# Key-remainder storage and full-height correction matmuls in both attention stages, with the DMA scratch reservation resized

A Trainium2 kernel in raw Bass, reviewed for correctness before it was run.

## The reference

~~~python
import math
import jax, jax.numpy as jnp
from jax import lax
import numpy as np
D_MODEL = 1024
BATCH = 1
SEQ = 512
DEPTH = 1
CHUNK = 64
Q_BLOCK = 128
PLE_DIM = 256
D_MIX = D_MODEL
D_ATTN = D_MIX // 2
D_CONV = D_MIX - D_ATTN
N_HEADS_A = 4
HEAD_DIM_V = D_ATTN // N_HEADS_A
HEAD_DIM_QK = HEAD_DIM_V // 2
CONV_WIDTH = 3
N_IN_PARTS = 8
D_IN = 4 * D_ATTN + 4 * D_CONV
EPS = 1e-6
SUBLN_EPS = 1e-5
def rms_norm(x, gain, eps=EPS):
    xf = x.astype(jnp.float32)
    y = xf * lax.rsqrt(jnp.mean(xf * xf, axis=-1, keepdims=True) + eps)
    return (y * gain.astype(jnp.float32)).astype(x.dtype)
def alibi_slopes(n_heads):
    return jnp.exp2(-8.0 * jnp.arange(1, n_heads + 1, dtype=jnp.float32) / n_heads)
def diff_attention(q, k, v, lam, slopes):
    seq = q.shape[1]
    scale = HEAD_DIM_QK ** -0.5
    outs = []
    for q0 in range(0, seq, Q_BLOCK):
        k_end = q0 + Q_BLOCK
        t = jnp.arange(q0, k_end)
        s = jnp.arange(k_end)
        scores = jnp.einsum('bqhmd,bkhmd->bhmqk', q[:, q0:k_end], k[:, :k_end]).astype(jnp.float32) * scale
        dist = jnp.abs(t[:, None] - s[None, :]).astype(jnp.float32)
        allowed = (s[None, :] // CHUNK) <= (t[:, None] // CHUNK)
        bias = jnp.where(allowed[None], -slopes[:, None, None] * dist[None], -jnp.inf)
        probs = jax.nn.softmax(scores + bias[None, :, None], axis=-1)
        weights = probs[:, :, 0] - lam * probs[:, :, 1]
        outs.append(jnp.einsum('bhqk,bkhd->bqhd', weights.astype(v.dtype), v[:, :k_end]))
    return jnp.concatenate(outs, axis=1)
def first_inputs(seed: int = 0) -> dict:
    key = jax.random.key(seed)
    ks = jax.random.split(key, 16)
    f32 = jnp.float32
    x = jax.random.normal(ks[0], (BATCH, SEQ, D_MODEL), f32)
    p = jax.random.normal(ks[1], (DEPTH, BATCH, SEQ, PLE_DIM), f32)
    pre_norm_gain = 1.0 + 0.02 * jax.random.normal(ks[2], (DEPTH, D_MODEL), f32)
    w_in = jax.random.normal(ks[3], (DEPTH, D_MODEL, D_IN), f32) * D_MODEL ** -0.5
    lambda_q1 = 0.1 * jax.random.normal(ks[4], (DEPTH, HEAD_DIM_QK), f32)
    lambda_k1 = 0.1 * jax.random.normal(ks[5], (DEPTH, HEAD_DIM_QK), f32)
    lambda_q2 = 0.1 * jax.random.normal(ks[6], (DEPTH, HEAD_DIM_QK), f32)
    lambda_k2 = 0.1 * jax.random.normal(ks[7], (DEPTH, HEAD_DIM_QK), f32)
    subln_gain = 1.0 + 0.02 * jax.random.normal(ks[8], (DEPTH, HEAD_DIM_V), f32)
    conv_w = jax.random.normal(ks[9], (DEPTH, CONV_WIDTH, D_CONV), f32) * CONV_WIDTH ** -0.5
    w_out = jax.random.normal(ks[10], (DEPTH, D_MIX, D_MODEL), f32) * D_MIX ** -0.5
    post_norm_gain = 1.0 + 0.02 * jax.random.normal(ks[11], (DEPTH, D_MODEL), f32)
    w_ple_proj = jax.random.normal(ks[12], (DEPTH, PLE_DIM, D_MODEL), f32) * PLE_DIM ** -0.5
    ple_norm_gain = 1.0 + 0.02 * jax.random.normal(ks[13], (DEPTH, D_MODEL), f32)
    w_ple_gate = jax.random.normal(ks[14], (DEPTH, D_MODEL, D_MODEL), f32) * D_MODEL ** -0.5
    return {"x": x, "p": p, "pre_norm_gain": pre_norm_gain, "w_in": w_in,
            "lambda_q1": lambda_q1, "lambda_k1": lambda_k1, "lambda_q2": lambda_q2,
            "lambda_k2": lambda_k2, "subln_gain": subln_gain, "conv_w": conv_w,
            "w_out": w_out, "post_norm_gain": post_norm_gain, "w_ple_proj": w_ple_proj,
            "ple_norm_gain": ple_norm_gain, "w_ple_gate": w_ple_gate}
def first_block(x, p, pre_norm_gain, w_in, lambda_q1, lambda_k1, lambda_q2, lambda_k2,
              subln_gain, conv_w, w_out, post_norm_gain, w_ple_proj, ple_norm_gain, w_ple_gate):
    bsz, seq, _ = x.shape
    slopes = alibi_slopes(N_HEADS_A)
    for i in range(DEPTH):
        lambda_init = 0.8 - 0.6 * math.exp(-0.3 * i)
        h = rms_norm(x, pre_norm_gain[i])
        proj = h @ w_in[i]
        q, k, v, z_a, b_gate, c_gate, u, z_c = jnp.split(proj, N_IN_PARTS, axis=-1)
        q = q.reshape(bsz, seq, N_HEADS_A, 2, HEAD_DIM_QK)
        k = k.reshape(bsz, seq, N_HEADS_A, 2, HEAD_DIM_QK)
        v = v.reshape(bsz, seq, N_HEADS_A, HEAD_DIM_V)
        lam = (jnp.exp(jnp.sum((lambda_q1[i] * lambda_k1[i]).astype(jnp.float32)))
               - jnp.exp(jnp.sum((lambda_q2[i] * lambda_k2[i]).astype(jnp.float32)))
               + lambda_init)
        attn = diff_attention(q, k, v, lam, slopes)
        attn = rms_norm(attn, subln_gain[i], SUBLN_EPS) * (1.0 - lambda_init)
        attn = attn.reshape(bsz, seq, D_ATTN) * jax.nn.silu(z_a)
        g = c_gate * u
        g_pad = jnp.pad(g, ((0, 0), (CONV_WIDTH - 1, 0), (0, 0)))
        conv = conv_w[i, 0] * g_pad[:, 0:seq]
        for j in range(1, CONV_WIDTH):
            conv = conv + conv_w[i, j] * g_pad[:, j:j + seq]
        conv_out = b_gate * conv * jax.nn.silu(z_c)
        mixed = jnp.concatenate([attn, conv_out], axis=-1) @ w_out[i]
        x = x + rms_norm(mixed, post_norm_gain[i])
        e = rms_norm(p[i] @ w_ple_proj[i], ple_norm_gain[i])
        x = x + jax.nn.sigmoid(x @ w_ple_gate[i]) * e
    return x
DEPTH_2 = 2
N_A_LAYERS = DEPTH_2 // 2
N_B_LAYERS = DEPTH_2 - N_A_LAYERS
CHUNK_2 = 128
A_WIDTH = 2 * D_MODEL
A_GROUPS = 8
A_GROUP_CH = A_WIDTH // A_GROUPS
HEAD_DIM = 64
N_Q_HEADS = D_MODEL // HEAD_DIM
N_KV_HEADS = 4
Q_PER_KV = N_Q_HEADS // N_KV_HEADS
B_WIDTH = N_Q_HEADS * HEAD_DIM
KV_WIDTH = N_KV_HEADS * HEAD_DIM
WINDOW = 128
BLOCK = 128
def rms_norm_2(x, g):
    xf = x.astype(jnp.float32)
    y = xf * lax.rsqrt(jnp.mean(xf * xf, axis=-1, keepdims=True) + EPS)
    return (y * g.astype(jnp.float32)).astype(x.dtype)
def layer_norm(x, g, b):
    xf = x.astype(jnp.float32)
    mu = jnp.mean(xf, axis=-1, keepdims=True)
    var = jnp.mean(jnp.square(xf - mu), axis=-1, keepdims=True)
    y = (xf - mu) * lax.rsqrt(var + EPS)
    return (y * g.astype(jnp.float32) + b.astype(jnp.float32)).astype(x.dtype)
def alibi_slopes_2(n_heads):
    return jnp.asarray(np.array([2.0 ** (-8.0 * (h + 1) / n_heads) for h in range(n_heads)], dtype=np.float32))
def gmlp_mixer(h, w_in, ln_g, ln_b, w_s, b_s, w_out):
    bsz, s_len, _ = h.shape
    u, v, z = jnp.split(h @ w_in, 3, axis=-1)
    u = jax.nn.gelu(u)
    v = layer_norm(jax.nn.gelu(v), ln_g, ln_b)
    n_chunks = s_len // CHUNK_2
    v = v.reshape(bsz, n_chunks, CHUNK_2, A_GROUPS, A_GROUP_CH)
    causal = jnp.tril(jnp.ones((CHUNK_2, CHUNK_2), dtype=bool))
    w_causal = jnp.where(causal[None], w_s, 0.0).astype(v.dtype)
    s = jnp.einsum('gts,bnsgc->bntgc', w_causal, v) + b_s.T[:, :, None].astype(v.dtype)
    s = s.reshape(bsz, s_len, A_WIDTH)
    y = u * s * jax.nn.silu(z)
    return y @ w_out
def swa_mixer(h, k, v, w_in, sinks, w_out):
    bsz, s_len, _ = h.shape
    q, z = jnp.split(h @ w_in, 2, axis=-1)
    q = q * (HEAD_DIM ** -0.5)
    n_blocks = s_len // BLOCK
    q_blocks = q.reshape(bsz, n_blocks, BLOCK, N_KV_HEADS, Q_PER_KV, HEAD_DIM).transpose(1, 0, 2, 3, 4, 5)
    pad = jnp.zeros((bsz, BLOCK, N_KV_HEADS, HEAD_DIM), k.dtype)
    k_pad = jnp.concatenate([pad, k], axis=1)
    v_pad = jnp.concatenate([pad, v], axis=1)
    r = jnp.arange(BLOCK)[:, None]
    c = jnp.arange(2 * BLOCK)[None, :]
    dist = BLOCK + r - c
    in_window = (dist >= 0) & (dist < WINDOW)
    slopes = alibi_slopes_2(N_Q_HEADS).reshape(N_KV_HEADS, Q_PER_KV)
    alibi = -slopes[:, :, None, None] * dist.astype(jnp.float32)
    sink = sinks.astype(jnp.float32).reshape(N_KV_HEADS, Q_PER_KV)[None, :, :, None]
    def block_fn(args):
        i, qb = args
        start = i * BLOCK
        kb = lax.dynamic_slice_in_dim(k_pad, start, 2 * BLOCK, axis=1)
        vb = lax.dynamic_slice_in_dim(v_pad, start, 2 * BLOCK, axis=1)
        logits = jnp.einsum('btkgd,bskd->bkgts', qb, kb).astype(jnp.float32) + alibi
        valid = in_window & ((start - BLOCK + c) >= 0)
        logits = jnp.where(valid, logits, -jnp.inf)
        m = jnp.maximum(jnp.max(logits, axis=-1), sink)
        p = jnp.exp(logits - m[..., None])
        denom = jnp.sum(p, axis=-1) + jnp.exp(sink - m)
        o = jnp.einsum('bkgts,bskd->btkgd', p.astype(vb.dtype), vb).astype(jnp.float32)
        o = o / denom.transpose(0, 3, 1, 2)[..., None]
        return o.astype(h.dtype)
    out = lax.map(block_fn, (jnp.arange(n_blocks), q_blocks))
    out = out.transpose(1, 0, 2, 3, 4, 5).reshape(bsz, s_len, B_WIDTH)
    y = out * jax.nn.silu(z)
    return y @ w_out
def second_inputs(seed: int = 0) -> dict:
    key = jax.random.key(seed)
    ks = jax.random.split(key, 20)
    f32 = jnp.float32
    nrm = lambda k, shape, scale: jax.random.normal(k, shape, f32) * scale
    x = jax.random.normal(ks[0], (BATCH, SEQ, D_MODEL), f32)
    a_w_in = nrm(ks[1], (N_A_LAYERS, D_MODEL, 3 * A_WIDTH), D_MODEL ** -0.5)
    a_ln_g = 1.0 + nrm(ks[2], (N_A_LAYERS, A_WIDTH), 0.05)
    a_ln_b = nrm(ks[3], (N_A_LAYERS, A_WIDTH), 0.02)
    a_w_s = nrm(ks[4], (N_A_LAYERS, A_GROUPS, CHUNK_2, CHUNK_2), CHUNK_2 ** -0.5)
    a_b_s = 1.0 + nrm(ks[5], (N_A_LAYERS, A_GROUPS, CHUNK_2), 0.1)
    a_w_out = nrm(ks[6], (N_A_LAYERS, A_WIDTH, D_MODEL), A_WIDTH ** -0.5)
    a_pre_g = 1.0 + nrm(ks[7], (N_A_LAYERS, D_MODEL), 0.05)
    a_post_g = 1.0 + nrm(ks[8], (N_A_LAYERS, D_MODEL), 0.05)
    kv_norm_g = 1.0 + nrm(ks[9], (D_MODEL,), 0.05)
    w_k = nrm(ks[10], (D_MODEL, KV_WIDTH), D_MODEL ** -0.5)
    w_v = nrm(ks[11], (D_MODEL, KV_WIDTH), D_MODEL ** -0.5)
    b_w_in = nrm(ks[12], (N_B_LAYERS, D_MODEL, 2 * B_WIDTH), D_MODEL ** -0.5)
    b_sinks = nrm(ks[13], (N_B_LAYERS, N_Q_HEADS), 0.5)
    b_w_out = nrm(ks[14], (N_B_LAYERS, B_WIDTH, D_MODEL), B_WIDTH ** -0.5)
    b_pre_g = 1.0 + nrm(ks[15], (N_B_LAYERS, D_MODEL), 0.05)
    b_post_g = 1.0 + nrm(ks[16], (N_B_LAYERS, D_MODEL), 0.05)
    return {"x": x, "a_w_in": a_w_in, "a_ln_g": a_ln_g, "a_ln_b": a_ln_b, "a_w_s": a_w_s,
            "a_b_s": a_b_s, "a_w_out": a_w_out, "a_pre_g": a_pre_g, "a_post_g": a_post_g,
            "kv_norm_g": kv_norm_g, "w_k": w_k, "w_v": w_v, "b_w_in": b_w_in, "b_sinks": b_sinks,
            "b_w_out": b_w_out, "b_pre_g": b_pre_g, "b_post_g": b_post_g}
def second_block(x, a_w_in, a_ln_g, a_ln_b, a_w_s, a_b_s, a_w_out, a_pre_g, a_post_g,
              kv_norm_g, w_k, w_v, b_w_in, b_sinks, b_w_out, b_pre_g, b_post_g):
    bsz, s_len, _ = x.shape
    h = x
    k_shared = None
    v_shared = None
    for layer in range(DEPTH_2):
        if layer < N_A_LAYERS:
            i = layer
            y = gmlp_mixer(rms_norm_2(h, a_pre_g[i]), a_w_in[i], a_ln_g[i], a_ln_b[i],
                           a_w_s[i], a_b_s[i], a_w_out[i])
            h = h + rms_norm_2(y, a_post_g[i])
            if layer == N_A_LAYERS - 1:
                kv_in = rms_norm_2(h, kv_norm_g)
                k_shared = (kv_in @ w_k).reshape(bsz, s_len, N_KV_HEADS, HEAD_DIM)
                v_shared = (kv_in @ w_v).reshape(bsz, s_len, N_KV_HEADS, HEAD_DIM)
        else:
            j = layer - N_A_LAYERS
            y = swa_mixer(rms_norm_2(h, b_pre_g[j]), k_shared, v_shared,
                          b_w_in[j], b_sinks[j], b_w_out[j])
            h = h + rms_norm_2(y, b_post_g[j])
    return h
def setup_inputs(seed=0):
    out = dict(first_inputs(seed))
    for name, value in second_inputs(seed + 1).items():
        if name != "x":
            out[name + "_2"] = value
    return out
def reference(
    x, p, pre_norm_gain, w_in, lambda_q1, lambda_k1, lambda_q2, lambda_k2, subln_gain, conv_w,
    w_out, post_norm_gain, w_ple_proj, ple_norm_gain, w_ple_gate, a_w_in_2, a_ln_g_2, a_ln_b_2,
    a_w_s_2, a_b_s_2, a_w_out_2, a_pre_g_2, a_post_g_2, kv_norm_g_2, w_k_2, w_v_2, b_w_in_2,
    b_sinks_2, b_w_out_2, b_pre_g_2, b_post_g_2,
):
    x = first_block(
        x, p, pre_norm_gain, w_in, lambda_q1, lambda_k1, lambda_q2, lambda_k2, subln_gain,
        conv_w, w_out, post_norm_gain, w_ple_proj, ple_norm_gain, w_ple_gate,
    )
    return second_block(
        x, a_w_in_2, a_ln_g_2, a_ln_b_2, a_w_s_2, a_b_s_2, a_w_out_2, a_pre_g_2, a_post_g_2,
        kv_norm_g_2, w_k_2, w_v_2, b_w_in_2, b_sinks_2, b_w_out_2, b_pre_g_2, b_post_g_2,
    )
_drawn_inputs = setup_inputs
def setup_inputs(seed=0):
    import zlib
    import numpy as np
    out = dict(_drawn_inputs(seed))
    spreads = {}
    factors = {'lambda_k1': 2.773,
     'lambda_q2': 2.922,
     'subln_gain': 13.305,
     'post_norm_gain': 8.912,
     'ple_norm_gain': 17.183,
     'a_ln_g_2': 17.826,
     'a_ln_b_2': 42.163,
     'a_b_s_2': 4.994,
     'a_pre_g_2': 2.682,
     'a_post_g_2': 4.545,
     'kv_norm_g_2': 3.906,
     'b_sinks_2': 30.096,
     'b_pre_g_2': 4.098,
     'b_post_g_2': 17.644}
    for name, (base, spread) in spreads.items():
        noise = np.random.default_rng([zlib.crc32(name.encode()), seed]).standard_normal(out[name].shape)
        drawn = base * np.exp(spread * noise) if base else spread * noise
        out[name] = __import__('jax').numpy.asarray(drawn.astype(out[name].dtype))
    for name, factor in factors.items():
        out[name] = (out[name] * factor).astype(out[name].dtype)
    return out
~~~

## The kernel before

This version passed the check below.

Parts that the change does not touch are left out, as marked.

~~~python
import math
from contextlib import ExitStack
import concourse.bass as bass
from concourse import mybir
P = 128
S = 512
T = S // P
D = 1024
KD = D // P
HALF = 512
NH1, DV1, DQK1 = 4, 128, 64
LAM_INIT = 0.8 - 0.6 * math.exp(0.0)
AW = 2048
KA = AW // P
NG = 8
NQ, NKV, DH = 16, 4, 64
PLE = 256
EPS, SUBLN_EPS = 1e-6, 1e-5
MASKED = 1e30
SLOPE1 = [2.0 ** (-8.0 * (h + 1) / NH1) for h in range(NH1)]
SLOPE2 = [2.0 ** (-8.0 * (h + 1) / NQ) for h in range(NQ)]
UNIT = 2048
RAW = UNIT // 2
def weight_units():
# ... lines 25 to 37 left out
    for half in range(2):
        for j in range(4 * half, 4 * half + 4):
            u += [("z4", j, "F", "a_w_in_2", 0, 2 * AW + 256 * j), ("u4", j, "F", "a_w_in_2", 0, 256 * j)]
        u += [(f"a{half}", 2 * c + kh, "T", "a_w_out_2", 8 * half + 4 * kh, 512 * c)
              for c in range(2) for kh in range(2)]
    u += [("v5", 0, "F", "w_v_2", 0, 0), ("k5", 0, "F", "w_k_2", 0, 0)]
# ... lines 44 to 47 left out
UNITS = weight_units()
SLOTTED = [n for n, u in enumerate(UNITS) if u[0] != "v5"]
SLOT = {n: k % 2 for k, n in enumerate(SLOTTED)}
SLOT_BEFORE = {n: SLOTTED[k - 2] for k, n in enumerate(SLOTTED) if k >= 2}
UNIT_NO = {(s, j): n for n, (s, j, *_) in enumerate(UNITS)}
# ... lines 53 to 66 left out
HEADS = {("v", 0, 0, t): 2 for t in range(T)} | {("wo", 0, 0, t): 3 for t in range(T)}
HEADS |= {("gate", 1, 1, 3): 2, ("a1", 1, 1, 2): 2, ("a1", 1, 1, 3): 2}
def tensor_order():
# ... lines 70 to 101 left out
    o += [("T", "v4", c, kh, t) for c in range(1, 4) for kh in range(2) for t in range(T)]
    for half in range(2):
        for j in range(4 * half, 4 * half + 4):
            o += [("F", s, 2 * j + f) for s in ("z4", "u4") for f in range(2)]
            o += [("s4", 2 * j + f) for f in range(2)]
        o += [("T", f"a{half}", c, kh, t) for c in range(2 - half) for kh in range(2) for t in range(T)]
    o += [("T", "a1", 1, 0, t) for t in (0, 1, 2)] + [("T", "a1", 1, 1, t) for t in (0, 1)] + [("T", "a1", 1, 0, 3)]
    o += [("Th", "a1", 1, 1, 2)] + turn("n", 0) + [("T", "a1", 1, 1, 2), ("Th", "a1", 1, 1, 3)]
# ... lines 110 to 129 left out
ORDER = tensor_order()
BLOCK = {b: n + 1 for n, b in enumerate(ORDER)}
# ... lines 132 to 155 left out
def opens(b):
# ... lines 157 to 162 left out
    if b[0] == "pv":
        return STEPS1[b[1]][1] == 0
    return True
def previous_in_bank():
    last, before = {}, {}
# ... lines 168 to 173 left out
BEFORE = previous_in_bank()
def program(nc, x, p, pre_norm_gain, w_in, lambda_q1, lambda_k1, lambda_q2, lambda_k2, subln_gain,
# ... lines 176 to 179 left out
    ALU, ACT, AX = mybir.AluOpType, mybir.ActivationFunctionType, mybir.AxisListType
    MATRICES = {"w_in": w_in[0], "w_out": w_out[0], "w_ple_proj": w_ple_proj[0],
# ... lines 182 to 184 left out
    with ctx:
        sb = lambda name, shape, dt=f32: ctx.enter_context(nc.sbuf_tensor(name, shape, dt))
        sem = lambda name: ctx.enter_context(nc.semaphore(name))
        raw = sb("raw", [P, 4, RAW])
        whi = sb("whi", [P, 2, UNIT], f32r)
        wlo = sb("wlo", [P, 2, UNIT], f32r)
        with nc.sbuf_tensor("zg", [P, KD, S], f32) as zg:
            pass
        actA_lo = sb("actA_lo", [P, KD, S], f32r)
        with nc.sbuf_tensor("o5", [P, KD, S], f32) as o5:
            pass
        actA_hi = sb("actA_hi", [P, KD, S], f32r)
        actB_hi, actB_lo = sb("actB_hi", [P, KD, S], f32r), sb("actB_lo", [P, KD, S], f32r)
        resid = sb("resid", [P, T, D])
        with nc.sbuf_tensor("parts", [P, 4, AW], f32r) as parts:
            pass
        big = sb("big", [P, 4, AW])
        with nc.sbuf_tensor("rests", [P, 6, HALF], f32r) as rests:
            pass
        gain = sb("gain", [P, 3, D])
        tok = sb("tok", [P, 2, D])
        acc = sb("acc", [P, 2, HALF])
        th = sb("th", [P, HALF])
        with nc.sbuf_tensor("pT1", [P, HALF], f32r) as pT1:
            pass
        junk = sb("junk", [P, HALF])
        ident, ones = sb("ident", [P, P]), sb("ones", [P, P])
        lamv, lams = sb("lamv", [P, 4, DQK1]), sb("lams", [P, 8])
        subg, convc = sb("subg", [P, 2]), sb("convc", [P, 3, 4])
        lng, lnb = sb("lng", [P, KA]), sb("lnb", [P, KA])
        kvg, bg = sb("kvg", [P, KD]), sb("bg", [P, KD])
        sinks = sb("sinks", [P, NQ])
        ss = sb("ss", [P, 8, T, 4])
        ms = sb("ms", [P, 8, T])
        rstd = sb("rstd", [P, 8, T])
        mhalf = sb("mhalf", [P, 1])
        ss_attn, ms_attn, r_attn = (sb(n, [P, NH1, T]) for n in ("ss_attn", "ms_attn", "r_attn"))
        mx, nmx, rs, rr = sb("mx", [P, 4]), sb("nmx", [P, 4]), sb("rs", [P, 4]), sb("rr", [P, 4])
        esk, den = sb("esk", [P, 4]), sb("den", [P, 4])
        vsum, nmu = sb("vsum", [P, T, 4]), sb("nmu", [P, 2, T])
        with ExitStack() as place:
            small = lambda name, shape: place.enter_context(nc.sbuf_tensor(name, shape, f32))
            smA, smB, smC = small("smA", [P, D]), small("smB", [P, D]), small("smC", [P, D])
            gcv = small("gcv", [P, 2, 2 + S])
        with ExitStack() as place:
            place.enter_context(nc.sbuf_tensor("kept", [P, 2 * D + HALF], f32))
            pT3 = place.enter_context(nc.sbuf_tensor("pT3", [P, 3, HALF], f32r))
        v5hi, v5lo = sb("v5hi", [P, UNIT], f32r), sb("v5lo", [P, UNIT], f32r)
        iot = smC[:, 0:HALF].bitcast(mybir.dt.int32)
        psum = [ctx.enter_context(nc.psum_tensor(f"bank{b}", [P, HALF], f32)) for b in range(8)]
        qT, kT, vtok, zaT = big[:, 0], big[:, 1], big[:, 2], big[:, 3]
        tile = lambda region, n: region[:, n * HALF:(n + 1) * HALF]
        q1 = lambda h, m: parts[:, m, h * HALF:(h + 1) * HALF]
        k1 = lambda h, m: (actB_hi, actB_lo)[m][:, h, :]
        k1_rest = lambda h: rests[:, h, :]
        base1 = smB[:, 0:HALF]
        bias1 = lambda h: smA[:, (h % 2) * HALF:(h % 2 + 1) * HALF]
        prob1 = lambda m: tok[:, 0, m * HALF:(m + 1) * HALF]
        wgt1, wgtT1 = tok[:, 1, 0:HALF], tok[:, 1, HALF:D]
        ptok = smC
        e_sb = lambda t: big[:, t, 0:D]
        wsr = gcv[:, :, :].rearrange("p a b -> p (a b)")[:, 0:NG * P]
        wcT, rwB, bsB = smA, smB, smC
        part_ = lambda t, c: big[:, t, c * HALF:(c + 1) * HALF]
        v5 = lambda t, part: parts[:, t, D + 256 * part:D + 256 * (part + 1)]
        khi = lambda g: parts[:, g, D + 512:D + 1024]
        klo = lambda g: rests[:, g + 2 * (g // 2), :]
        q5 = lambda f, m: parts[:, 2 * (f // 2 % 2) + f % 2, m * HALF:(m + 1) * HALF]
        bias2 = lambda g: (smA if g % 2 == 0 else smB)[:, :].rearrange("p (h k) -> p h k", h=4)
        dist2 = smC[:, 0:256]
        prob2 = lambda s: tok[:, s % 2, :].rearrange("p (h k) -> p h k", h=4)
        pThi = lambda kt: pT3[:, kt, :]
        pTlo = lambda kt: pT1[:, :] if kt else pT3[:, 2, :]
        def halves_of(n, c):
            w = slice(c * HALF, (c + 1) * HALF)
            if UNITS[n][0] == "v5":
                return v5hi[:, w], v5lo[:, w]
            return whi[:, SLOT[n], w], wlo[:, SLOT[n], w]
        ACTS = {"x": (actA_hi, actA_lo), "p": (actA_hi, actA_lo), "x1": (actA_hi, actA_lo),
                "h": (actB_hi, actB_lo), "n": (actB_hi, actB_lo)}
        READS = {**dict.fromkeys(("q", "k", "v", "za", "b", "c", "u", "zc"), (actA_hi, actA_lo)),
# ... lines 266 to 277 left out
        BY_HALF = ("m1", "x2", "a", "f")
        NORMS = {n: k for k, n in enumerate(("x", "m1", "e", "x2", "ln", "a", "h3", "f"))}
# ... lines 280 to 288 left out
        base_step, lam_step, lam_exp, cols_scaled = (sem("base_step"), sem("lam_step"), sem("lam_exp"),
                                                     sem("cols_scaled"))
        q1_hi, q1_lo, k1_hi, k1_lo, v_copied = (sem("q1_hi"), sem("q1_lo"), sem("k1_hi"), sem("k1_lo"),
                                                sem("v_copied"))
        za_tanh, za_gated, c_copied, g_made = sem("za_tanh"), sem("za_gated"), sem("c_copied"), sem("g_made")
# ... lines 294 to 316 left out
        o5_copied = sem("o5_copied")
        z5_tanh, z5_gated, y5_made = sem("z5_tanh"), sem("z5_gated"), sem("y5_made")
        f_gained, out_ready = sem("f_gained"), sem("out_ready")
        def kt0_steps(s):
            g, b = STEPS2[s]
            return 3 * g + b
        def emptied(b):
            kind = b[0]
            if kind == "tr":
                name, t, j = b[1:]
                return lo[name], (2 * t + j if name != "p" else j) + 1
            if kind == "F":
                s, f = b[1:]
                if s == "k5":
                    return k5_lo, 4 * (f + 1)
                if s == "q5":
                    return q5_lo, 2 * (f + 1)
                if s in ("q", "k"):
                    return {"q": q1_lo, "k": k1_lo}[s], 2 * (f + 1)
                return {"za": za_gated, "c": c_copied, "u": g_made,
                        "b": b_mult, "zc": zc_gated, "z4": z4_gated, "u4": u4_gelu,
                        "z5": z5_gated}[s], f + 1
            if kind == "T":
                s, c, _, t = b[1:]
                return {"v": (v_copied, t + 1), "wo": (post_scaled, 2 * t + c + 1),
                        "gate": (gate_tanh, 4 * c + t + 1), "v4": (v_gelu, 4 * c + t + 1),
                        "a0": (part_copied, 4 * c + t + 1), "a1": (part_added, 4 * c + t + 1),
                        "f": (f_gained, 4 * c + t + 1)}[s]
            a = b[1]
            if kind == "t5":
                return (pt_lo[1], a + 1) if b[2] else (pt_lo[0], kt0_steps(a))
            return {"sc": (scored, 2 * a + b[-1] + 1), "tw": (wt_copied, a + 1),
                    "pv": (attn_copied, a // 4 + 1), "ta": (attn_out, a + 1),
                    "ple": (squared["e"], 2 * a + b[-1] + 1), "wt": (wct_copied, a + 1),
                    "rw": (rw_copied, a + 1), "s4": (s4_scaled, a + 1), "v5": (v5_lo, a + 1),
                    "s5": (s5_scored, 4 * a + 2 * b[-1] + 2), "o5": (o5_copied, 2 * a + 2)}[kind]
        def last_block(n):
# ... lines 354 to 363 left out
        def _(sp):
# ... lines 365 to 385 left out
            for n, v in enumerate((lambda_q1, lambda_k1, lambda_q2, lambda_k2)):
                sp.dma_start(lamv[:, n], spread(v[0:1, :], DQK1)).then_inc(small_in, 16)
            sp.dma_start(sinks[:, :], spread(b_sinks_2[0:1, :], NQ)).then_inc(small_in, 16)
            with nc.allow_non_contiguous_dma(reason="columns of gains, a few KB"):
# ... lines 390 to 423 left out
            for t in range(T):
                for c in range(2):
                    half = slice(c * HALF, (c + 1) * HALF)
                    sp.wait_ge(out_ready, 2 * t + c + 1)
                    sp.dma_start(out[0, t * P:(t + 1) * P, half], resid[:, t, half]).then_inc(stored, 16)
            sp.wait_ge(stored, 2 * 16 * T)
        @block.gpsimd
        def _(pool):
# ... lines 432 to 460 left out
            def split_half(n):
# ... lines 462 to 482 left out
                for i in range(2):
                    H, _ = halves_of(u, 2 * (n % 2) + i)
# ... lines 485 to 488 left out
                for i in range(2):
                    H, L = halves_of(u, 2 * (n % 2) + i)
                    pool.wait_ge(w_hi, 2 * n + i + 1)
                    ins = pool.tensor_tensor(L, src[:, i * HALF:(i + 1) * HALF], H.bitcast(f32), ALU.subtract)
                ins.then_inc(w_lo, 1)
            def mask_ws():
# ... lines 495 to 537 left out
        def _(act):
            A = nc.scalar.activation
# ... lines 540 to 580 left out
            for f in range(4):
                act.wait_ge(pe_block, BLOCK["F", "k", f])
                for m in range(2):
                    for half in range(2):
                        A(k1(f, m)[half * DQK1:(half + 1) * DQK1, :],
                          psum[bank_of(("F", "k", f))][m * DQK1:(m + 1) * DQK1, :], ACT.Copy).then_inc(k1_hi, 1)
            def job_out(i):
                s, f = JOBS1[i]
# ... lines 589 to 724 left out
            def h3_out(t):
                for c in range(2):
                    act.wait_ge(h3_ready, 2 * t + c + 1)
                    square("h3", t, c, resid[:, t, c * HALF:(c + 1) * HALF])
            for half in range(2):
                for j in range(4 * half, 4 * half + 4):
                    for f in range(2):
                        z4_out(2 * j + f)
                    for f in range(2):
                        u4_out(2 * j + f)
                    for f in (2 * j, 2 * j + 1):
                        act.wait_ge(y4_made, f + 1)
                        A(actA_hi[:, f % KD, :], acc[:, f % 2, :], ACT.Copy).then_inc(hi["y4"], 1)
                if half == 0:
                    for c in range(2):
                        for t in range(T):
                            act.wait_ge(pe_block, BLOCK["T", "a0", c, 1, t])
                            A(part_(t, c), psum[t + 4 * c][:, :], ACT.Copy).then_inc(part_copied, 1)
            def k5_out(j):
                act.wait_ge(pe_block, BLOCK["F", "k5", j])
                bank = psum[bank_of(("F", "k5", j))]
                for g in range(2):
                    for half in range(2):
                        A(khi(2 * j + g)[half * DH:(half + 1) * DH, :], bank[g * DH:(g + 1) * DH, :],
                          ACT.Copy).then_inc(k5_hi, 1)
            def q5_out(f):
# ... lines 751 to 753 left out
                for m in range(2):
                    rows = slice(m * DH, (m + 1) * DH)
                    A(q5(f, m)[rows, :], psum[bank_of(("F", "q5", f))][rows, :], ACT.Copy, scale=DH ** -0.5)\
                        .then_inc(q5_hi, 1)
            def turned_n(t):
# ... lines 759 to 786 left out
            for i in range(SLOTS2 + 2):
# ... lines 788 to 798 left out
                if 2 <= i < 18:
                    g, b = STEPS2[i - 2]
                    act.wait_ge(pe_block, BLOCK["o5", i - 2])
                    for m in range(2):
                        A(o5[m * DH:(m + 1) * DH, 2 * g:2 * g + 2, b * P:(b + 1) * P],
                          psum[3][0:DH, :].rearrange("p (f m s) -> p m f s", f=2, m=2)[:, m], ACT.Copy)\
                            .then_inc(o5_copied, 1)
                if i < 16:
# ... lines 807 to 821 left out
        def _(dve):
            V = nc.vector
            def rest(name, t, j):
# ... lines 825 to 828 left out
                H, L = ACTS[name]
                if name == "p":
                    V.tensor_tensor(L[:, j, :], bank, H[:, j, :].bitcast(f32), ALU.subtract).then_inc(lo[name], 1)
                else:
                    at = (slice(None), slice(4 * j, 4 * j + 4), slice(t * P, (t + 1) * P))
                    V.tensor_tensor(L[at], bank.rearrange("p (k c) -> p k c", k=4), H[at].bitcast(f32),
                                    ALU.subtract).then_inc(lo[name], 1)
            def normed(name, norm, t, g, turn):
                dve.wait_ge(rstd_ready[norm], t + 1)
# ... lines 838 to 866 left out
            dve.wait_ge(lam_exp, 1)
            V.tensor_tensor(lams[:, 4:5], lams[:, 3:4], lams[:, 2:3], ALU.subtract).then_inc(lam_step, 1)
            dve.wait_ge(lam_step, 3)
            V.tensor_scalar(lams[:, 5:6], lams[:, 4:5], -LAM_INIT, None, ALU.add).then_inc(lam_step, 1)
            V.tensor_scalar(subg[:, 1:2], subg[:, 0:1], 0.5 * (1.0 - LAM_INIT), None, ALU.mult).then_inc(cols_scaled, 1)
            V.tensor_scalar(convc[:, :, :], convc[:, :, :], 0.5, None, ALU.mult).then_inc(cols_scaled, 1)
            V.tensor_scalar(lng[:, :], lng[:, :], 0.5, None, ALU.mult).then_inc(cols_scaled, 1)
            V.tensor_scalar(lnb[:, :], lnb[:, :], 0.5, None, ALU.mult).then_inc(cols_scaled, 1)
            dve.wait_ge(base_step, 3)
            dve.wait_ge(tok_ready["x"], T)
            for f in range(NH1):
                for m in range(2):
                    own = slice(m * DQK1, (m + 1) * DQK1)
                    other = slice((1 - m) * DQK1, (2 - m) * DQK1)
                    dve.wait_ge(q1_hi, 2 * f + m + 1)
                    V.scalar_tensor_tensor(q1(f, m)[other, :], psum[bank_of(("F", "q", f))][own, :], DQK1 ** -0.5,
                                           q1(f, m)[own, :].bitcast(f32), ALU.mult, ALU.subtract).then_inc(q1_lo, 1)
            for f in range(NH1):
                for m in range(2):
                    own = slice(m * DQK1, (m + 1) * DQK1)
                    dve.wait_ge(k1_hi, 4 * f + 2 * m + 2)
                    V.tensor_tensor(k1_rest(f)[own, :], psum[bank_of(("F", "k", f))][own, :],
                                    k1(f, m)[own, :].bitcast(f32), ALU.subtract).then_inc(k1_lo, 1)
            def job_in(i):
                s, f = JOBS1[i]
                bank = psum[bank_of(("F", s, f))][:, :]
                g0 = gcv[:, f % 2, :]
                if s == "za":
                    dve.wait_ge(za_tanh, f + 1)
                    V.scalar_tensor_tensor(tile(zaT, f), th[:, :], 1.0, bank, ALU.add, ALU.mult)\
                        .then_inc(za_gated, 1)
                if s == "u":
                    dve.wait_ge(c_copied, f + 1)
                    dve.wait_ge(pe_block, BLOCK["F", s, f])
                    V.tensor_tensor(g0[:, 2:2 + S], bank, g0[:, 2:2 + S], ALU.mult).then_inc(g_made, 1)
                if s == "b":
                    a = acc[:, f % 2, :]
                    dve.wait_ge(cols_scaled, 2)
                    dve.wait_ge(g_made, f + 1)
                    if f >= 2:
                        dve.wait_ge(lo["conv"], f - 1)
# ... lines 908 to 923 left out
            def conv_lo(i):
                s, f = JOBS1[i]
                if s == "zc":
                    dve.wait_ge(hi["conv"], f + 1)
                    V.tensor_tensor(actB_lo[:, 4 + f, :], acc[:, f % 2, :], actB_hi[:, 4 + f, :].bitcast(f32),
                                    ALU.subtract).then_inc(lo["conv"], 1)
            def scores(i):
                h, qt = STEPS1[i]
# ... lines 932 to 956 left out
            for i in range(SLOTS1 + 2):
# ... lines 958 to 978 left out
                if i >= 7 and i % 4 == 3:
                    h = i // 4 - 1
                    dve.wait_ge(hi["attn"], h + 1)
                    V.tensor_tensor(actB_lo[:, h, :], tile(kT, h), actB_hi[:, h, :].bitcast(f32),
                                    ALU.subtract).then_inc(lo["attn"], 1)
            def post(name, done, t, g, ready):
                dve.wait_ge(rstd_ready[name], t + 1)
# ... lines 986 to 1010 left out
            def gate_in(c, t):
                n = 4 * c + t
                half = slice(c * HALF, (c + 1) * HALF)
                dve.wait_ge(gate_tanh, n + 1)
                dve.wait_ge(e_normed, t + 1)
                if n:
                    dve.wait_ge(x2_ready, n)
                V.scalar_tensor_tensor(acc[:, 0, :], th[:, :], 1.0, e_sb(t)[:, half], ALU.add, ALU.mult)\
                    .then_inc(gate_mult, 1)
                dve.wait_ge(gate_mult, n + 1)
                V.scalar_tensor_tensor(resid[:, t, half], acc[:, 0, :], 0.5, resid[:, t, half], ALU.mult,
                                       ALU.add).then_inc(x2_ready, 1)
            for t in range(T):
# ... lines 1024 to 1079 left out
            for half in range(2):
                for j in range(4 * half, 4 * half + 4):
# ... lines 1082 to 1093 left out
                    for f in (2 * j, 2 * j + 1):
                        dve.wait_ge(hi["y4"], f + 1)
                        V.tensor_tensor(actA_lo[:, f % KD, :], acc[:, f % 2, :], actA_hi[:, f % KD, :].bitcast(f32),
                                        ALU.subtract).then_inc(lo["y4"], 1)
            def part_in(c, t):
                dve.wait_ge(pe_block, BLOCK["T", "a1", c, 1, t])
# ... lines 1100 to 1109 left out
            def h3_in(t):
                dve.wait_ge(rstd_ready["a"], t + 1)
                dve.wait_ge(a_gained, 4 + t + 1)
                for c in range(2):
                    half = slice(c * HALF, (c + 1) * HALF)
                    V.scalar_tensor_tensor(resid[:, t, half], gained(c)(t), rstd[:, NORMS["a"], t:t + 1],
                                           resid[:, t, half], ALU.mult, ALU.add).then_inc(h3_ready, 1)
            def rest_n(t):
                for j in range(2):
# ... lines 1119 to 1204 left out
            for j in range(2):
                bank = psum[bank_of(("F", "k5", j))]
                for g in range(2):
                    dve.wait_ge(k5_hi, 4 * j + 2 * g + 2)
                    own = slice(g * DH, (g + 1) * DH)
                    for half in range(2):
                        V.tensor_tensor(klo(2 * j + g)[half * DH:(half + 1) * DH, :], bank[own, :],
                                        khi(2 * j + g)[own, :].bitcast(f32), ALU.subtract).then_inc(k5_lo, 1)
            def q5_rest(f):
                for m in range(2):
                    own, other = slice(m * DH, (m + 1) * DH), slice((1 - m) * DH, (2 - m) * DH)
                    dve.wait_ge(q5_hi, 2 * f + m + 1)
                    V.scalar_tensor_tensor(q5(f, m)[other, :], psum[bank_of(("F", "q5", f))][own, :], DH ** -0.5,
                                           q5(f, m)[own, :].bitcast(f32), ALU.mult, ALU.subtract).then_inc(q5_lo, 1)
            q5_rest(0)
            q5_rest(1)
            dve.wait_ge(dist_made, 4)
            for i in range(SLOTS2 + 2):
                if i < 16:
                    scores2(i)
                for kt in ((0, 1) if STEPS2[i - 1][1] else (1,)) if 1 <= i < 17 else ():
                    dve.wait_ge(pt_hi[kt], i if kt else kt0_steps(i - 1))
                    V.tensor_tensor(pTlo(kt), psum[bank_of(("t5", i - 1, kt))][:, :], pThi(kt).bitcast(f32),
                                    ALU.subtract).then_inc(pt_lo[kt], 1)
                if i < 16:
                    probs2(i)
# ... lines 1231 to 1236 left out
                for f in (f for f in MEET2 if MEET2[f] == i - 1):
                    dve.wait_ge(hi["y5"], f + 1)
                    V.tensor_tensor(actA_lo[:, f, :], acc[:, f % 2, :], actA_hi[:, f, :].bitcast(f32),
                                    ALU.subtract).then_inc(lo["y5"], 1)
                for f in (f for f in MEET2 if MEET2[f] == i):
                    if f >= 2:
# ... lines 1243 to 1254 left out
            for t in range(T):
# ... lines 1256 to 1258 left out
                for c in range(2):
                    half = slice(c * HALF, (c + 1) * HALF)
                    V.scalar_tensor_tensor(resid[:, t, half], part_(t, c), rstd[:, NORMS["f"], t:t + 1],
                                           resid[:, t, half], ALU.mult, ALU.add).then_inc(out_ready, 1)
        @block.tensor
        def _(pe):
            M = nc.tensor.matmul
            def exact(out_, whi_, wlo_, xhi_, xlo_, start, stop):
                M(out_, whi_, xhi_, start=start, stop=False)
                M(out_, whi_, xlo_, start=False, stop=False)
                return M(out_, wlo_, xhi_, start=False, stop=stop)
            def weights_of(stage, j, first_half=False):
                n = UNIT_NO[stage, j]
                pe.wait_ge(w_lo, 2 * n + (1 if first_half else 2))
                return whi[:, SLOT[n], :], wlo[:, SLOT[n], :]
            def feature_major(kind, stage, f):
                H, L = weights_of(stage, f // 2)
                aH, aL = READS[stage]
                tokens = slice(0, S)
                if stage == "k5":
                    tokens = slice(0, S // 2) if kind == "Fa" else slice(S // 2, S)
                aH, aL = aH[:, :, tokens], aL[:, :, tokens]
                out_ = psum[bank_of(("F", stage, f))][:, tokens]
                first, last = (0, KD // 2) if kind == "Fk" else (KD // 2 * ((stage, f) in JOBS2), KD)
                for k in range(first, last):
                    c = slice(k * 256 + (f % 2) * P, k * 256 + (f % 2) * P + P)
                    ins = exact(out_, H[:, c], L[:, c], aH[:, k, :], aL[:, k, :], k == 0, k == KD - 1)
                return ins
            def token_major(stage, c, kh, t, head=False):
                first = HEADS.get((stage, c, kh, t), 0)
                H, L = weights_of(stage, 2 * c + kh, head and first <= 2)
                aH, aL = READS[stage]
                bank = bank_of(("T", stage, c, kh, t))
                rows = slice(t * P, (t + 1) * P)
                for k in range(first) if head else range(first, 4):
                    w = slice(k * HALF, (k + 1) * HALF)
                    a = 4 * kh + k
                    ins = exact(psum[bank][:, :], aH[:, a, rows], aL[:, a, rows], H[:, w], L[:, w],
                                kh == 0 and k == 0, kh == 1 and k == 3)
                return ins
# ... lines 1299 to 1309 left out
            def ready(b):
# ... lines 1311 to 1326 left out
                if kind in ("T", "Th"):
                    c, kh, t = b[2:]
                    if s == "v":
                        pe.wait_ge(lo["x"], 2 * t + 1 + kh)
                    if s == "wo":
                        pe.wait_ge(*((lo["attn"], NH1 - (kind == "Th")) if kh == 0 else (lo["conv"], 4)))
                    if s in ("gate", "v4"):
                        pe.wait_ge(lo["x1" if s == "gate" else "h"], 2 * t + 1 + kh)
                    if s in ("a0", "a1"):
                        pe.wait_ge(lo["y4"], KD * int(s[1]) + 4 * (kh + 1))
                    if s == "f":
                        pe.wait_ge(lo["y5"], 4 * (kh + 1))
                if kind == "ple":
                    pe.wait_ge(lo["p"], 2)
                if kind == "v5":
                    pe.wait_ge(lo["n"], 2 * (s + 1))
                if kind == "sc":
                    pe.wait_ge(q1_lo, 2 * (s // 4) + 2)
                    pe.wait_ge(k1_lo, 2 * (s // 4) + 2)
                if kind == "tw":
                    pe.wait_ge(weighed, s + 1)
                if kind == "pv":
                    pe.wait_ge(wt_copied, s + 1)
                    if s:
                        pe.wait_ge(attn_sq, s)
                    pe.wait_ge(v_copied, T)
                if kind == "ta":
                    pe.wait_ge(attn_normed, s + 1)
                if kind == "wt":
                    pe.wait_ge(ws_masked, 1)
                if kind == "rw":
                    pe.wait_ge(wct_copied, 2)
                if kind == "s4":
                    pe.wait_ge(v_normed, T)
                if kind == "s5":
                    pe.wait_ge(q5_lo, 4 * (s // 4) + 4)
                    pe.wait_ge(k5_lo, 8)
                if kind == "t5":
                    pe.wait_ge(prob5, 4 * (s + 1))
                if kind == "o5":
                    pe.wait_ge(v5_lo, T)
                    pe.wait_ge(pt_lo[1], s + 1)
                    if STEPS2[s][1]:
                        pe.wait_ge(pt_lo[0], kt0_steps(s))
            def work(b):
                kind = b[0]
                bank = psum[bank_of(b)]
                if kind == "tr":
                    return turn(*b[1:])
                if kind in ("F", "Fa", "Fk"):
                    return feature_major(*b)
                if kind in ("T", "Th"):
                    return token_major(*b[1:], head=kind == "Th")
                if kind == "sc":
                    i, m = b[1:]
                    h, qt = STEPS1[i]
                    rows = slice(m * DQK1, (m + 1) * DQK1)
                    n = (qt + 1) * P
                    q = q1(h, m)[:, qt * P:(qt + 1) * P]
                    M(bank[:, 0:n], q, k1(h, m)[:, 0:n], start=True, stop=False)
                    return M(bank[:, 0:n], q[rows], k1_rest(h)[rows, 0:n], start=False, stop=True)
                if kind == "tw":
                    for k in range(STEPS1[b[1]][1] + 1):
                        c = slice(k * P, (k + 1) * P)
                        ins = nc.tensor.transpose(bank[:, c], wgt1[:, c], ident[:, :])
                    return ins
                if kind == "pv":
                    h, qt = STEPS1[b[1]]
                    for k in range(qt + 1):
                        ins = M(bank[:, qt * P:(qt + 1) * P], wgtT1[:, k * P:(k + 1) * P],
                                tile(vtok, k)[:, h * P:(h + 1) * P], start=k == 0, stop=k == qt)
                    return ins
                if kind == "ta":
                    for k in range(T):
                        c = slice(k * P, (k + 1) * P)
                        ins = nc.tensor.transpose(bank[:, c], tile(qT, b[1])[:, c], ident[:, :])
                    return ins
                if kind == "ple":
                    t, c = b[1:]
                    H, L = weights_of("ple", 0)
                    rows = slice(t * P, (t + 1) * P)
                    for k in range(2):
                        w = slice(k * D + c * HALF, k * D + (c + 1) * HALF)
                        ins = exact(bank[:, :], actA_hi[:, k, rows], actA_lo[:, k, rows], H[:, w], L[:, w],
                                    k == 0, k == 1)
                    return ins
# ... lines 1413 to 1417 left out
                if kind == "rw":
                    return M(bank[:, :], ones[:, :], wcT[:, b[1] * HALF:(b[1] + 1) * HALF], start=True, stop=True)
                if kind == "s4":
                    f = b[1]
                    for n in range(T):
                        ins = M(bank[:, n * P:(n + 1) * P], big[:, n, f * P:(f + 1) * P],
                                wcT[:, (f // 2) * P:(f // 2 + 1) * P], start=True, stop=True)
                    return ins
                if kind == "v5":
                    t = b[1]
                    n = UNIT_NO["v5", 0]
                    pe.wait_ge(w_lo, 2 * n + 2)
                    rows = slice(t * P, (t + 1) * P)
                    for k in range(KD):
                        H, L = halves_of(n, k // 2)
                        w = slice((k % 2) * 256, (k % 2 + 1) * 256)
                        ins = exact(bank[:, 0:256], actB_hi[:, k, rows], actB_lo[:, k, rows], H[:, w], L[:, w],
                                    k == 0, k == KD - 1)
                    return ins
                if kind == "s5":
                    i, m = b[1:]
                    g, blk = STEPS2[i]
                    k0 = 0 if blk else P
                    keys = slice((blk - 1) * P + k0, (blk + 1) * P)
                    rows = slice(m * DH, (m + 1) * DH)
                    for j in range(2):
                        out_ = bank[:, j * 256 + k0:(j + 1) * 256]
                        q = q5(2 * g + j, m)[:, blk * P:(blk + 1) * P]
                        M(out_, q, khi(g)[:, keys], start=True, stop=False)
                        ins = M(out_, q[rows], klo(g)[rows, keys], start=False, stop=True)
                    return ins
                if kind == "t5":
                    i, kt = b[1:]
                    for h in range(4):
                        ins = nc.tensor.transpose(bank[:, h * P:(h + 1) * P],
                                                  prob2(i)[:, h, kt * P:(kt + 1) * P], ident[:, :])
                    return ins
                if kind == "o5":
                    g, blk = STEPS2[b[1]]
                    kts = (0, 1) if blk else (1,)
                    for kt in kts:
                        vH, vL = (v5(blk - 1 + kt, part)[:, g * DH:(g + 1) * DH] for part in range(2))
                        ins = exact(bank[0:DH, :], vH, vL, pThi(kt), pTlo(kt), kt == kts[0], kt == 1)
                    return ins
            pe.wait_ge(ident_made, 1)
            pe.wait_ge(ones_made, 1)
            for b in ORDER:
                if BEFORE.get(b) is not None:
                    pe.wait_ge(*emptied(BEFORE[b]))
                ready(b)
                work(b).then_inc(pe_block, 1)
_INS = ["x", "p", "pre_norm_gain", "w_in", "lambda_q1", "lambda_k1", "lambda_q2", "lambda_k2",
        "subln_gain", "conv_w", "w_out", "post_norm_gain", "w_ple_proj", "ple_norm_gain", "w_ple_gate",
        "a_w_in_2", "a_ln_g_2", "a_ln_b_2", "a_w_s_2", "a_b_s_2", "a_w_out_2", "a_pre_g_2",
        "a_post_g_2", "kv_norm_g_2", "w_k_2", "w_v_2", "b_w_in_2", "b_sinks_2", "b_w_out_2",
        "b_pre_g_2", "b_post_g_2"]
def kernel(**inputs):
    import numpy as np
    import concourse.bacc as bacc
    from concourse.bass_utils import run_bass_kernel_spmd
    nc = bacc.Bacc("TRN2", target_bir_lowering=False, num_devices=1)
    arrays, args = {}, []
    for name in _INS:
        a = np.ascontiguousarray(inputs[name])
        arrays[f"in_{name}"] = a
        args.append(nc.dram_tensor(f"in_{name}", a.shape, mybir.dt.from_np(a.dtype), kind="ExternalInput").ap())
    args.append(nc.dram_tensor("out_dram", (1, S, D), mybir.dt.float32, kind="ExternalOutput").ap())
    program(nc, *args)
    r = run_bass_kernel_spmd(nc, [arrays], core_ids=[0])
    return r.results[0]["out_dram"]
~~~

## The change

Each score is formed from a stacked query (rounded half on one set of 64 rows, remainder on the other) against a rounded key, followed by a correction against the key's remainder. The change runs that correction over all 128 rows in both attentions, so it contracts the same rows as the first matmul and also picks up the remainder-times-remainder term. The first attention therefore keeps a remainder per head and per map, copied to both row halves: six in `rests` and two in a new `rests2`. The DMA scratch is reduced to make room for the new tensor.

~~~diff
--- before.py
+++ after.py
@@ -221,8 +221,9 @@
         ss_attn, ms_attn, r_attn = (sb(n, [P, NH1, T]) for n in ("ss_attn", "ms_attn", "r_attn"))
         mx, nmx, rs, rr = sb("mx", [P, 4]), sb("nmx", [P, 4]), sb("rs", [P, 4]), sb("rr", [P, 4])
         esk, den = sb("esk", [P, 4]), sb("den", [P, 4])
         vsum, nmu = sb("vsum", [P, T, 4]), sb("nmu", [P, 2, T])
+        rests2 = sb("rests2", [P, 2, HALF], f32r)
         with ExitStack() as place:
             small = lambda name, shape: place.enter_context(nc.sbuf_tensor(name, shape, f32))
             smA, smB, smC = small("smA", [P, D]), small("smB", [P, D]), small("smC", [P, D])
             gcv = small("gcv", [P, 2, 2 + S])
@@ -235,9 +236,9 @@
         qT, kT, vtok, zaT = big[:, 0], big[:, 1], big[:, 2], big[:, 3]
         tile = lambda region, n: region[:, n * HALF:(n + 1) * HALF]
         q1 = lambda h, m: parts[:, m, h * HALF:(h + 1) * HALF]
         k1 = lambda h, m: (actB_hi, actB_lo)[m][:, h, :]
-        k1_rest = lambda h: rests[:, h, :]
+        k1_rest = lambda h, m: rests[:, 2 * h + m, :] if h < 3 else rests2[:, m, :]
         base1 = smB[:, 0:HALF]
         bias1 = lambda h: smA[:, (h % 2) * HALF:(h % 2 + 1) * HALF]
         prob1 = lambda m: tok[:, 0, m * HALF:(m + 1) * HALF]
         wgt1, wgtT1 = tok[:, 1, 0:HALF], tok[:, 1, HALF:D]
@@ -331,9 +332,9 @@
                     return k5_lo, 4 * (f + 1)
                 if s == "q5":
                     return q5_lo, 2 * (f + 1)
                 if s in ("q", "k"):
-                    return {"q": q1_lo, "k": k1_lo}[s], 2 * (f + 1)
+                    return (q1_lo, 2 * (f + 1)) if s == "q" else (k1_lo, 4 * (f + 1))
                 return {"za": za_gated, "c": c_copied, "u": g_made,
                         "b": b_mult, "zc": zc_gated, "z4": z4_gated, "u4": u4_gelu,
                         "z5": z5_gated}[s], f + 1
             if kind == "T":
@@ -884,10 +885,12 @@
             for f in range(NH1):
                 for m in range(2):
                     own = slice(m * DQK1, (m + 1) * DQK1)
                     dve.wait_ge(k1_hi, 4 * f + 2 * m + 2)
-                    V.tensor_tensor(k1_rest(f)[own, :], psum[bank_of(("F", "k", f))][own, :],
-                                    k1(f, m)[own, :].bitcast(f32), ALU.subtract).then_inc(k1_lo, 1)
+                    for half in range(2):
+                        V.tensor_tensor(k1_rest(f, m)[half * DQK1:(half + 1) * DQK1, :],
+                                        psum[bank_of(("F", "k", f))][own, :], k1(f, m)[own, :].bitcast(f32),
+                                        ALU.subtract).then_inc(k1_lo, 1)
             def job_in(i):
                 s, f = JOBS1[i]
                 bank = psum[bank_of(("F", s, f))][:, :]
                 g0 = gcv[:, f % 2, :]
@@ -1341,9 +1344,9 @@
                 if kind == "v5":
                     pe.wait_ge(lo["n"], 2 * (s + 1))
                 if kind == "sc":
                     pe.wait_ge(q1_lo, 2 * (s // 4) + 2)
-                    pe.wait_ge(k1_lo, 2 * (s // 4) + 2)
+                    pe.wait_ge(k1_lo, 4 * (s // 4) + 4)
                 if kind == "tw":
                     pe.wait_ge(weighed, s + 1)
                 if kind == "pv":
                     pe.wait_ge(wt_copied, s + 1)
@@ -1379,13 +1382,12 @@
                     return token_major(*b[1:], head=kind == "Th")
                 if kind == "sc":
                     i, m = b[1:]
                     h, qt = STEPS1[i]
-                    rows = slice(m * DQK1, (m + 1) * DQK1)
                     n = (qt + 1) * P
                     q = q1(h, m)[:, qt * P:(qt + 1) * P]
                     M(bank[:, 0:n], q, k1(h, m)[:, 0:n], start=True, stop=False)
-                    return M(bank[:, 0:n], q[rows], k1_rest(h)[rows, 0:n], start=False, stop=True)
+                    return M(bank[:, 0:n], q, k1_rest(h, m)[:, 0:n], start=False, stop=True)
                 if kind == "tw":
                     for k in range(STEPS1[b[1]][1] + 1):
                         c = slice(k * P, (k + 1) * P)
                         ins = nc.tensor.transpose(bank[:, c], wgt1[:, c], ident[:, :])
@@ -1438,14 +1440,13 @@
                     i, m = b[1:]
                     g, blk = STEPS2[i]
                     k0 = 0 if blk else P
                     keys = slice((blk - 1) * P + k0, (blk + 1) * P)
-                    rows = slice(m * DH, (m + 1) * DH)
                     for j in range(2):
                         out_ = bank[:, j * 256 + k0:(j + 1) * 256]
                         q = q5(2 * g + j, m)[:, blk * P:(blk + 1) * P]
                         M(out_, q, khi(g)[:, keys], start=True, stop=False)
-                        ins = M(out_, q[rows], klo(g)[rows, keys], start=False, stop=True)
+                        ins = M(out_, q, klo(g)[:, keys], start=False, stop=True)
                     return ins
                 if kind == "t5":
                     i, kt = b[1:]
                     for h in range(4):
@@ -1474,9 +1475,9 @@
 def kernel(**inputs):
     import numpy as np
     import concourse.bacc as bacc
     from concourse.bass_utils import run_bass_kernel_spmd
-    nc = bacc.Bacc("TRN2", target_bir_lowering=False, num_devices=1)
+    nc = bacc.Bacc("TRN2", target_bir_lowering=False, num_devices=1, dynamic_dma_scratch_size=1024)
     arrays, args = {}, []
     for name in _INS:
         a = np.ascontiguousarray(inputs[name])
         arrays[f"in_{name}"] = a
~~~

## The check

The check is the build for the chip, then a run in the instruction-level simulator with its race detector on. The run must end, and the outputs must be finite and agree with the reference within bounds. The ways it can end:

A. it passes
B. a data race: two accesses to the same memory (SBUF, PSUM or DRAM) that nothing orders, a PSUM bank conflict among them
C. a semaphore race: a wait that different increments can meet, or an increment or clear that is not ordered with a wait and can change what the wait sees
D. deadlock or hang: instructions wait on each other for ever, whether the build finds the cycle, the simulator stops, or the run times out
E. NaN or inf turns up in an output or on the way
F. wrong values: finite, but they differ from the reference by more than the check allows
G. a read of memory that was never written or still holds another tile's data, or an access out of bounds
H. the build refuses the kernel: no space, an operand or instruction that the hardware rules do not allow, or a check of the builder such as low-precision accumulation
I. the chip stops the program with an error

## The review, before the run

**Layout and values, first attention.** `q1(h, m)` holds the rounded query on `own` rows and its remainder on `other` rows. ACT writes `k1(h, m)` identically on both halves. The old correction used only `q[rows]` against `k1_rest(h)[rows]`. The new one contracts 128 rows, so both halves of `k1_rest(h, m)` must hold the remainder of map m. The new `for half in range(2)` loop writes both from `bank[own]` minus `k1(f, m)[own]`. The added term is q_lo·k_lo, which belongs to the exact product, so accuracy does not suffer.

**Layout, second attention.** `klo(2 * j + g)` was already written on both halves. `q5` is stacked the same way as `q1`. Dropping `rows` therefore reads only initialised bytes. The wait `k5_lo, 8` covers 2 banks × 2 groups × 2 halves, and `q5_lo, 4 * (s // 4) + 4` is unchanged.

**Semaphore counts.** `k1_lo` now rises by 4 per head, 16 in all. The score wait `4 * (s // 4) + 4` gives 4, 8, 12, 16. The bank release `4 * (f + 1)` gives the same values. `k1_hi` still rises by 4 per head, and the DVE wait `4 * f + 2 * m + 2` covers both halves of map m. No visible wait keeps the old count of 2 per head, and DVE is the only incrementer in the code shown. No cycle is added.

**PSUM.** DVE reads each key bank four times instead of two. While it reads map 0 on rows 0–63, ACT may read map 1 on rows 64–127. Those are different quadrants, and the Trainium skill's PSUM page says a collision needs the same bank and the same quadrant. The accumulation group keeps its start and stop flags and its column range.

**DVE operand rules.** Each subtraction has one PSUM and one SBUF input, both starting at `own`. Only the output moves to the other half, a form the `klo` code already uses.

**Space.** `rests2` costs 2 × 512 × 4 = 4096 bytes per partition. The existing tensors add up to about 212.4 KB. The Trainium skill's SBUF page puts trn2 at 224 KiB (229376 bytes), less a 16 KiB descriptor scratch, which leaves 212992. The tensor would not fit without the scratch change. With 1024 bytes reserved the limit is 228352 and the need is about 216.6 KB. The visible DMAs are issued from `sp`. A GpSimd DMA in an omitted range would be the only user likely to notice the smaller scratch.

**Aliasing, the place of least trust.** `rests` is released before `gain` is allocated, and both are 12288 bytes, so slots 2g and 2g+1 are `gain[:, g]`. The old remainders used slots 0–3, that is `gain[:, 0]` and `gain[:, 1]`. Head 2 now uses slots 4 and 5, which are `gain[:, 2]`.
- Earlier readers: `dve.wait_ge(tok_ready["x"], T)` precedes these writes, so the pre-norm gain is consumed whichever row holds it.
- Later loads into rows 0 and 1: these rows now hold heads 0 and 1 instead of heads 0–1 and 2–3. Their last reads come no later than before, so the existing waits still suffice.
- Load into row 2: the `sp` lines that load gains are not shown. If row 2 were filled before the head 2 scores, the DMA would race with the DVE writes, or the gain would be overwritten. The gains for `m1` and `e` are needed only after attention, and `sp` issues in order. A load placed behind those for rows 0 and 1 would therefore inherit their wait.
- `klo` already uses slots 4 and 5 and skips 2 and 3, so row liveness was considered when those slots were chosen, though for a later phase.

Head 3 goes to fresh memory with no alias in the visible code. Its bytes are written on both halves before the wait for 16 lets PE read them.

Nothing visible breaks. The open risk is when `gain[:, 2]` is loaded, followed by the builder argument.

A 64%, B 17%, C 1%, D 2%, E 1%, F 7%, G 2%, H 5%, I 1%.

Forecast: A

## The result

The version passed the check. It also gave the right result on a Trainium2 chip.

## An earlier try

An earlier version of this change read memory that it had not written, or went out of bounds:

~~~text
RuntimeError: Attempt to read data for sbuf tensor rests2 (id: 59) accessed memory that's potentially conflicting with
  - gcv (line 226, 
~~~

From that version to this one:

~~~diff
--- before.py
+++ after.py
@@ -216,27 +216,27 @@
         sinks = sb("sinks", [P, NQ])
         ss = sb("ss", [P, 8, T, 4])
         ms = sb("ms", [P, 8, T])
         rstd = sb("rstd", [P, 8, T])
         mhalf = sb("mhalf", [P, 1])
         ss_attn, ms_attn, r_attn = (sb(n, [P, NH1, T]) for n in ("ss_attn", "ms_attn", "r_attn"))
         mx, nmx, rs, rr = sb("mx", [P, 4]), sb("nmx", [P, 4]), sb("rs", [P, 4]), sb("rr", [P, 4])
         esk, den = sb("esk", [P, 4]), sb("den", [P, 4])
         vsum, nmu = sb("vsum", [P, T, 4]), sb("nmu", [P, 2, T])
+        rests2 = sb("rests2", [P, 2, HALF], f32r)
         with ExitStack() as place:
             small = lambda name, shape: place.enter_context(nc.sbuf_tensor(name, shape, f32))
             smA, smB, smC = small("smA", [P, D]), small("smB", [P, D]), small("smC", [P, D])
             gcv = small("gcv", [P, 2, 2 + S])
         with ExitStack() as place:
             place.enter_context(nc.sbuf_tensor("kept", [P, 2 * D + HALF], f32))
             pT3 = place.enter_context(nc.sbuf_tensor("pT3", [P, 3, HALF], f32r))
         v5hi, v5lo = sb("v5hi", [P, UNIT], f32r), sb("v5lo", [P, UNIT], f32r)
-        rests2 = sb("rests2", [P, 2, HALF], f32r)
         iot = smC[:, 0:HALF].bitcast(mybir.dt.int32)
         psum = [ctx.enter_context(nc.psum_tensor(f"bank{b}", [P, HALF], f32)) for b in range(8)]
         qT, kT, vtok, zaT = big[:, 0], big[:, 1], big[:, 2], big[:, 3]
         tile = lambda region, n: region[:, n * HALF:(n + 1) * HALF]
         q1 = lambda h, m: parts[:, m, h * HALF:(h + 1) * HALF]
         k1 = lambda h, m: (actB_hi, actB_lo)[m][:, h, :]
         k1_rest = lambda h, m: rests[:, 2 * h + m, :] if h < 3 else rests2[:, m, :]
         base1 = smB[:, 0:HALF]
         bias1 = lambda h: smA[:, (h % 2) * HALF:(h % 2 + 1) * HALF]
~~~

## Which parts matter

Each of these was run through the same check:

- the change without its part at lines 1447 to 1478 (from `ins = M(out_, q[rows], klo(g)[rows, keys], start=False, stop=True)`) of the kernel before: was refused by the build ("AssertionError: ran out of SBUF while allocating tensor gcv (dt.float32[128, 2, 514]); need 4112B, have 224B (base=229120, top=229344) /   line 1486, in kernel: program(nc, *args) /   line 229, in program: gcv = small("gcv", [P, 2, 2 + S])")

## Why

**Space.** `rests2` takes 2 × 512 × 4 = 4096 bytes per partition. The reduced run decides whether it needs the scratch cut: "need 4112B, have 224B (base=229120, top=229344)". That run also put back the 64-row `s5` correction, which allocates nothing, so the refusal comes from the missing `dynamic_dma_scratch_size=1024`. Take 4096 off that base and `gcv` ends at 225024 + 4112 = 229136, which is 208 bytes below the top, so the old kernel fitted. With `rests2` and the default scratch `gcv` would end at 233232, 3888 bytes over. If the default is 16 KiB taken from the low end, the cut lowers every base by 15360 and `gcv` ends at 217872. Where the scratch lies is inferred.

**Where `rests2` is declared.** The earlier try declared it after `v5hi` and `v5lo`. Count from the base shared by the overlaid tensors:
- `smA`, `smB` and `smC` take 12288 bytes, and `gcv` takes 4112 more, so it ends at 16400.
- `v5hi` and `v5lo` start again from the same base and end at 16384.
- A tensor declared next starts at 16384, on the last 16 bytes of `gcv`.

Those bytes are `gcv[:, 1, 510:514]` and the first four columns of `rests2[:, 0, :]`. The first attention's `u` job writes there through `g0[:, 2:2 + S]` when `f` is odd, and head 3's scores read there. The simulator refused the read and named `gcv`. Declared before `with ExitStack() as place:`, `rests2` moves that base up and nothing shares its bytes.

**Counts of `k1_lo`.** DVE alone raises it in the code above, four times per head. The score wait `4 * (s // 4) + 4` and the release `4 * (f + 1)` both give 4, 8, 12, 16. A score wait left at `2 * (s // 4) + 2` would be met for head 0 after map 0's two halves, before `k1_rest(0, 1)` is written. A release left at `2 * (f + 1)` would by itself no longer keep PE from head 0's bank until map 1 is read. Neither was run.

**PSUM banks.** ACT adds two to `k1_hi` per map. DVE's wait `4 * f + 2 * m + 2` lets it read rows 0–63 for map 0 while ACT may read rows 64–127, which are other quadrants. For map 1 the wait is 4f + 4, when ACT has finished the bank. The fourth `k1_lo` of a head therefore also implies that ACT is done with it.

**Rows of the correction.** All 128 rows now enter it, so both halves need the same remainder. `for half in range(2)` writes them for the first attention; `klo` already had both. `q1` and `q5` hold the rounded half on one set of rows and the remainder on the other, so the new term is q_lo·k_lo. Writing only `own` would leave 64 unwritten rows in the contraction (not run).

**Aliasing of `rests`.** `rests` and `gain` both take 12288 bytes at one place, so head 2's slots 4 and 5 are `gain[:, 2]`. `dve.wait_ge(tok_ready["x"], T)` comes before the key remainders. The pass shows that no later load of that row collided in the run. Which wait orders such a load is not settled by the quoted lines.

No run isolates the `s5` change, so nothing shows how much accuracy either full-height correction brings.

## On a chip

The run on a Trainium2 chip also gave the right result, so little stays open for these inputs. On the smaller DMA scratch: the Trainium skill's page Debugging Trainium Hangs names too many descriptors for the carveout on the Pool queue as a cause of hangs. The DMAs quoted above are issued from `sp`, which does not use that ring.

## The review in hindsight

The forecast was right. The deciding steps were the `k1_lo` recount (4, 8, 12, 16 at both waits), the check that both row halves of each remainder are written, and the space sum. "The tensor would not fit without the scratch change" is what the reduced run then showed.

The space figures were close but not exact. The review took the scratch off the top, for a limit of 212992 by default and 228352 with the smaller scratch. The tool printed a top of 229344 with the default scratch in force, which suggests that the reservation moves the base and not the top. The margin comes out nearly the same.

One right step was left without its reason. The review named `gain[:, 2]` as the place of least trust and closed `rests2` with "Head 3 goes to fresh memory with no alias in the visible code". That is true, but it rests entirely on the declaration standing before the `place` block. The sum 16400 against 16384 was available in the code and would have shown that the same line a few lines lower overlaps `gcv`. The earlier try failed exactly there.

## What to carry to other kernels

When tensors are overlaid by closing and reopening allocation scopes, compute the end of every overlay before adding a tensor. One declared after the last overlay can begin below the end of a longer, earlier one, here by 16 bytes. A tensor that must be alive beside all overlays of one region belongs outside that region, here before the first of them, and its size then counts under the tallest one. When the number of increments per trip changes, recompute every wait on that semaphore, bank releases included.
